# A change to a kernel

A Trainium2 kernel in raw Bass. Each change is traced through the code before it is run; then its result is given, and at the end why.

## The inputs

From the reference program:

~~~python
D_MODEL = 1024
BATCH = 1
SEQ = 512
DEPTH = 1
GRID_W = 64
HEAD_DIM = 64
ATTN_WIDTH = D_MODEL // 2
N_ATTN_HEADS = ATTN_WIDTH // HEAD_DIM
N_KV_HEADS = N_ATTN_HEADS // 4
KV_WIDTH = N_KV_HEADS * HEAD_DIM
SSM_WIDTH = D_MODEL // 2
SSM_HEAD_DIM = 64
SSM_HEADS = SSM_WIDTH // SSM_HEAD_DIM
SSM_GROUPS = 2
SSM_STATE = 128
SSM_CHUNK = 128
CONV_K = 5
XBC_WIDTH = SSM_WIDTH + 2 * SSM_GROUPS * SSM_STATE
D_MIX = ATTN_WIDTH + SSM_WIDTH
IN_SPLITS = (ATTN_WIDTH,
             ATTN_WIDTH + KV_WIDTH,
             ATTN_WIDTH + 2 * KV_WIDTH,
             ATTN_WIDTH + 2 * KV_WIDTH + SSM_WIDTH,
             ATTN_WIDTH + 2 * KV_WIDTH + SSM_WIDTH + XBC_WIDTH)
IN_WIDTH = IN_SPLITS[-1] + 2 * SSM_HEADS
Q_BLOCK = 128
ROPE_THETA = 10000.0
ROPE_AXIS_DIM = HEAD_DIM // 2
N_EXPERTS = 32
TOP_K = 4
D_EXPERT = D_MODEL
SWIGLU_LIMIT = 7.0
SWIGLU_ALPHA = 1.702
MOE_BLOCK = 128
EPS = 1e-6
kernel_name = "hymba_ssd_axial_gqa_moe_encoder"
_drawn_inputs = setup_inputs
def setup_inputs(seed: int = 0) -> dict:
    key = jax.random.key(seed)
    ks = jax.random.split(key, 24)
    f32 = jnp.float32
    nrm = lambda k, shape, s: jax.random.normal(k, shape, f32) * s
    gain = lambda k, shape: 1.0 + 0.02 * jax.random.normal(k, shape, f32)
    dt0 = jnp.exp(jax.random.uniform(ks[7], (DEPTH, 2, SSM_HEADS), f32) * (math.log(0.1) - math.log(0.001)) + math.log(0.001))
    return {
        "x": nrm(ks[0], (BATCH, SEQ, D_MODEL), 1.0),
        "norm_mix": gain(ks[1], (DEPTH, D_MODEL)),
        "w_in": nrm(ks[2], (DEPTH, D_MODEL, IN_WIDTH), D_MODEL ** -0.5),
        "q_norm": gain(ks[3], (DEPTH, HEAD_DIM)),
        "k_norm": gain(ks[4], (DEPTH, HEAD_DIM)),
        "conv_w": nrm(ks[5], (DEPTH, CONV_K, XBC_WIDTH), CONV_K ** -0.5),
        "conv_b": nrm(ks[6], (DEPTH, XBC_WIDTH), 0.02),
        "dt_bias": dt0 + jnp.log(-jnp.expm1(-dt0)),
        "a_log": jnp.log(jax.random.uniform(ks[8], (DEPTH, 2, SSM_HEADS), f32, 1.0, 16.0)),
        "d_skip": gain(ks[9], (DEPTH, SSM_HEADS)),
        "ssm_norm": gain(ks[10], (DEPTH, SSM_WIDTH)),
        "attn_norm": gain(ks[11], (DEPTH, ATTN_WIDTH)),
        "w_out": nrm(ks[12], (DEPTH, D_MIX, D_MODEL), D_MIX ** -0.5),
        "norm_ffn": gain(ks[13], (DEPTH, D_MODEL)),
        "w_router": nrm(ks[14], (DEPTH, D_MODEL, N_EXPERTS), D_MODEL ** -0.5),
        "b_router": nrm(ks[15], (DEPTH, N_EXPERTS), 0.01),
        "w_gate": nrm(ks[16], (DEPTH, N_EXPERTS, D_MODEL, D_EXPERT), D_MODEL ** -0.5),
        "b_gate": nrm(ks[17], (DEPTH, N_EXPERTS, D_EXPERT), 0.01),
        "w_up": nrm(ks[18], (DEPTH, N_EXPERTS, D_MODEL, D_EXPERT), D_MODEL ** -0.5),
        "b_up": nrm(ks[19], (DEPTH, N_EXPERTS, D_EXPERT), 0.01),
        "w_down": nrm(ks[20], (DEPTH, N_EXPERTS, D_EXPERT, D_MODEL), D_EXPERT ** -0.5),
        "b_down": nrm(ks[21], (DEPTH, N_EXPERTS, D_MODEL), 0.01),
    }
def setup_inputs(seed=0):
    import zlib
    import numpy as np
    out = dict(_drawn_inputs(seed))
    spreads = {}
    factors = {'d_skip': 13.317, 'b_router': 2.782, 'b_gate': 8.0, 'b_up': 24.381, 'b_down': 8.0}
    for name, (base, spread) in spreads.items():
        noise = np.random.default_rng([zlib.crc32(name.encode()), seed]).standard_normal(out[name].shape)
        drawn = base * np.exp(spread * noise) if base else spread * noise
        out[name] = __import__('jax').numpy.asarray(drawn.astype(out[name].dtype))
    for name, factor in factors.items():
        out[name] = (out[name] * factor).astype(out[name].dtype)
    return out
~~~

## The kernel

This version passes the check below. Parts that the changes do not touch are left out, as marked.

~~~python
import concourse.bass as bass
from concourse import mybir
from collections import namedtuple
from contextlib import ExitStack
import numpy as np
F32 = mybir.dt.float32
F32R = mybir.dt.float32r
I32 = mybir.dt.int32
U32 = mybir.dt.uint32
ALU = mybir.AluOpType
ACT = mybir.ActivationFunctionType
AX = mybir.AxisListType
P = 128
SEQ, DM = 512, 1024
NT = SEQ // P
# ... lines 16 to 63 left out
Visit = namedtuple("Visit", "n b j G off ring turns units gathers scattered")
# ... lines 65 to 75 left out
def turning_uses():
# ... lines 77 to 79 left out
    (v0,), (v1,) = AT[0], AT[1]
    uses += [("d", v0, 0), ("x", v0, 0), ("x", v0, 1), ("r", v0, 0), ("d", v1, 0), ("r", v1, 0)]
# ... lines 82 to 108 left out
TURNING = turning_uses()
# ... lines 110 to 114 left out
C_LE, C_GE, C_GT, C_LT, C_ID, C_ONE, C_SLOT = (n * P for n in range(7))
# ... lines 116 to 134 left out
C_END = C_SIN + NT * HD
# ... lines 136 to 138 left out
def parameters(inputs):
    def columns(a):
        return a.reshape(-1, P).T
# ... lines 142 to 154 left out
def constants():
# ... lines 156 to 158 left out
    for at, m in ((C_LE, t <= q), (C_GE, t >= q), (C_GT, t > q), (C_LT, t < q), (C_ID, t == q)):
# ... lines 160 to 193 left out
def units():
# ... lines 195 to 223 left out
    return u + ["cum", "cnt", "cnc", "rnk", "prm"]
# ... lines 225 to 235 left out
def hybrid_layer(nc, d, out, hn):
    ctx = ExitStack()
    with ctx:
# ... lines 239 to 252 left out
        const = take(C_END)
        c_le, c_ge, c_gt, c_lt, ident, ones, slot_rank = (const[:, n * P:(n + 1) * P] for n in range(7))
        cos_t = cut(const[:, C_COS:C_SIN], NT, HD)
        sin_t = cut(const[:, C_SIN:C_END], NT, HD)
        eps_c, row_c, tok_c = const[:, C_EPS:C_EPS + 1], const[:, C_ROW:C_ROW + 1], const[:, C_TOK:C_FOLD]
        one_c = ones[:, 0:1]
        fold_c = const[:, C_FOLD:C_COS]
        rep_c, rep64_c, repsp_c = (const[:, n:n + P] for n in (C_REP, C_R64, C_RSP))
        gm_c = const[:, C_GM:C_EPS]
        iota, far_c = const[:, C_IOTA:C_IOTA + NE], const[:, C_FAR:C_TOK]
        q4_c, qb_c, rk_c, cap_c, kcol_c = (const[:, n:n + 1] for n in (C_Q4, C_QB, C_RK, C_CAP, C_KCOL))
        h2_c, hb_c = const[:, C_H2:C_H2 + 1], const[:, C_HB:C_HB + 1]
# ... lines 265 to 319 left out
        nb = [take(2) for _ in range(2)]
# ... lines 321 to 329 left out
        idx_g, idx_w = [take(1) for _ in range(2)], [take(1) for _ in range(2)]
        pay = [cut(take(NT * 2), NT, 2) for _ in range(2)]
        dmask = [cut(take(MAX_GROUPS * 2), MAX_GROUPS, 2) for _ in range(2)]
        sidx = [take(MAX_GROUPS) for _ in range(8)]
        wv = [take(MAX_GROUPS) for _ in range(8)]
# ... lines 335 to 343 left out
        onehot = const[:, 0:NT * P]
# ... lines 345 to 370 left out
        pair = [ctx.enter_context(nc.psum_tensor(f"pair{n}", [P, 1024], F32)) for n in range(4)]
        bank = [pair[n // 2][:, n % 2 * 512:n % 2 * 512 + 512] for n in range(8)]
# ... lines 373 to 378 left out
        def wait_full(eng, u):
            turn, b = where[u]
            eng.wait_ge(psum_full[b], turn + 1)
            return bank[b]
# ... lines 383 to 405 left out
        s_of, s_ofree = sem("attn_full"), sem("attn_taken")
# ... lines 407 to 463 left out
        def visit(v):
            j, g, off = VISITS[v]
            turns = {(k, h): at_turn[k, v, h] for k, vv, h in TURNING if vv == v}
            return Visit(v, v % 2, j, g, off, v % 8, turns, {m: at_unit[m, v] for m in range(3)}, v // 2, scattered[v])
        visit_at = [[visit(v) for v in vs_] for vs_ in AT]
        every_visit = [vi for vs_ in visit_at for vi in vs_]
        def over_visit(q):
            turns, units_ = {}, {}
            for c, u in enumerate(OVER_USES):
                turn, bank_ = divmod(len(TURNING) + c, 2)
                turns[u] = (3 * q + turn, bank_)
# ... lines 475 to 477 left out
            return Visit(q + NV, 0, None, MAX_GROUPS, None, 0, turns, units_, q + (NV + 1) // 2,
# ... lines 479 to 491 left out
        def turn_bank(b):
            return bank[7 - b]
        def wait_turned(eng, use):
            turn, b = use
            eng.wait_ge(s_tfull[b], turn + 1)
            return turn_bank(b)
# ... lines 498 to 549 left out
        def _(sp):
# ... lines 551 to 560 left out
            sp.dma_start(const, d["const"]).then_inc(s_const, 16)
# ... lines 562 to 634 left out
        def _(pool):
# ... lines 636 to 683 left out
            def gather(vi):
                pool.wait_ge(s_idx, vi.n + 1)
                if back := before(vi, 2):
                    wait_turned(pool, back.turns["x", 1])
# ... lines 688 to 737 left out
        def _(act):
# ... lines 739 to 836 left out
            for s in range(STEPS):
# ... lines 838 to 853 left out
                if (i := turn_at(s, RS, 4)) is not None:
                    if i:
                        act.wait_ge(s_ofree, i)
                    copy_out(f"rs{i}", rsT)
                if (i := turn_at(s, RS + 2, 4)) is not None:
                    act.wait_ge(s_ofree, i + 1)
# ... lines 860 to 887 left out
            def take_rows(vi):
# ... lines 889 to 891 left out
                for h in range(2):
                    use = vi.turns["x", h]
# ... lines 894 to 906 left out
            def take_act(vi):
                if back := before(vi, 2):
                    wait_unit(act, back.units[2])
                for h in range(last_part(vi) + 1):
                    use = vi.turns["a", h]
# ... lines 912 to 945 left out
        def _(dve):
# ... lines 947 to 1137 left out
            for s in range(STEPS):
                if (i := turn_at(s, RS + 2, 4)) is not None:
# ... lines 1140 to 1143 left out
                    tt(mixaT[i % 2], cut(bank[7][:, :], NH // 2, P), cut(rsT, NH // 2, P)).then_inc(s_ofree, 1)
# ... lines 1145 to 1224 left out
            def onehots(vi, e, tiles=range(NT)):
                if vi.n:
                    if back := next((w for w in every_visit[vi.n - 1::-1] if (w.off > 0) == (vi.off > 0)), None):
                        wait_turned(dve, back.turns["d", 0])
                onehot_tiles(vi, e, tiles)
                v.tensor_copy(pay[vi.b], payload[:, :, bass.ds(e, 1), :].rearrange("p a b c -> p a (b c)")).then_inc(s_oh, 1)
            def index(vi):
                c = spread(vi)
                use = vi.turns["d", 0]
# ... lines 1234 to 1247 left out
            def places(vi):
                use = vi.turns["r", 0]
# ... lines 1250 to 1269 left out
            def gate(vi, lk):
                if back := before(vi, 2):
                    wait_turned(dve, back.turns["a", last_part(back)])
# ... lines 1273 to 1296 left out
            (v0,), (v1,) = visit_at[0], visit_at[1]
            dve.wait_ge(s_pay, 1)
            onehots(v0, 0, (NT - 1,))
            index(v0)
# ... lines 1301 to 1314 left out
            ps = wait_full(dve, "rnk")
            freed(v.tensor_scalar(out=here, in0=ps[:, 0:NE], scalar1=rk_c, scalar2=None, op0=ALU.is_equal), "rnk")
            wait_taken(dve, "rnk")
# ... lines 1318 to 1326 left out
            ps = wait_full(dve, "prm")
            v.tensor_copy(expert_i.bitcast(I32), ps[:, 0:NE]).then_inc(s_tab, 1)
            freed(v.tensor_copy(cape, ps[:, NE:2 * NE]), "prm")
            wait_taken(dve, "prm")
            dve.wait_ge(s_tab, 1)
            onehots(v1, position_expert(dve, 1))
            places(v0)
# ... lines 1334 to 1341 left out
            link(v.tensor_tensor_scan(out=cume, data0=ones[:, 0:NE], data1=nch, initial=0.0, op0=ALU.mult, op1=ALU.add))
# ... lines 1343 to 1419 left out
        def _(pe):
            T = nc.tensor
            def begin(u):
                turn, b = where[u]
                if turn:
                    pe.wait_ge(psum_free[b], turn)
                return bank[b]
            def end(ins, u):
                ins.then_inc(psum_full[where[u][1]], 1)
            def transposes(u, ins_):
                ps = begin(u)
                for n, a in enumerate(ins_):
                    k = a.shape[0]
                    last = T.transpose(ps[:, n * P:n * P + k], a, ident[0:k, 0:k])
                end(last, u)
            def conv_product(ps, ch, k):
                return T.matmul(ps[:, :], w_in[:, k, XBC0 + ch * P:XBC0 + (ch + 1) * P], hTm[:, k, :],
                                start=(k == 0), stop=(k == KT - 1))
            four = [(ch, begin(f"xb{ch}")) for ch in CHANNELS[:4]]
            for k in range(KT):
                if k == KT - 1:
                    pe.wait_ge(s_rd, NT)
                    ps = begin("rb")
                    end(T.matmul(ps[:, :], ones, rdiag.rearrange("p a b -> p (a b)"), start=True, stop=True), "rb")
# ... lines 1444 to 1449 left out
            ps = begin("dt")
            for kk in range(KT // 4):
                for g in range(4):
                    last = T.matmul(ps[32 * g:32 * g + 32, :], w_in[:, 4 * kk + g, DT0 - 16:INW], hTm[:, 4 * kk + g, :],
                                    start=(kk == 0), stop=(kk == KT // 4 - 1))
            end(last, "dt")
            for n, ch in enumerate(CHANNELS[4:]):
                ps = begin(f"xb{ch}")
# ... lines 1458 to 1460 left out
                if n == 0:
                    wait_taken(pe, "dt")
                    ps = begin("dtr")
                    for t in range(NT):
                        last = T.matmul(ps[:, t * 16:(t + 1) * 16], dtT[:, t * P:(t + 1) * P], fold_c,
                                        start=True, stop=True)
                    end(last, "dtr")
            def project(u, t, a, b, src=None, w=None):
                src, w = (hTm, w_in) if src is None else (src, w)
                ps = begin(u)
                for k in range(KT):
                    last = T.matmul(ps[:, 0:b - a], src[:, k, t * P:(t + 1) * P], w[:, k, a:b],
# ... lines 1473 to 1479 left out
            def decays(c):
                if c == NT:
                    return
                ps = begin(f"cb{c}")
                for g in range(SG):
                    last = T.matmul(ps[:, g * P:(g + 1) * P], xc[:, 4 + g, c * P:(c + 1) * P],
                                    xc[:, 6 + g, c * P:(c + 1) * P], start=True, stop=True)
                end(last, f"cb{c}")
                for di, beyond in (("f", c_gt), ("b", c_lt)):
                    for g in range(SG):
                        u, k = f"sg{c}{di}{g}", k_seg[0]
                        pe.wait_ge(s_sm, k + 1)
                        ps = begin(u)
                        end(T.matmul(ps[:, :], beyond, sm[k % 2].rearrange("p a b -> p (a b)"), start=True, stop=True), u)
# ... lines 1494 to 1499 left out
            ps = cut(begin("cs")[:, 0:NT * 48], NT, 48)
            f, b = da[:, :, 0:SH], da[:, :, SH:2 * SH]
            for n, (m, r) in enumerate(((c_le, f), (c_ge, b), (c_gt, f), (c_lt, b))):
                T.matmul(ps[:, :, n * 8:n * 8 + 8], m, r, start=True, stop=True)
            end(T.matmul(ps[:, :, 32:48], ones, da, start=True, stop=True), "cs")
# ... lines 1505 to 1522 left out
            for c in range(NT):
# ... lines 1524 to 1527 left out
                ps = begin(f"yd{c}")
                xdtf, xdtb, xwf, xwb = xd[c % 2]
                for h in range(SH):
                    g, hh = divmod(h, HPG)
                    o = slice(h * HD, (h + 1) * HD)
                    T.matmul(ps[:, o], gdec[c % 2][g][:, hh, :], xdtf[:, o], start=True, stop=False)
                    last = T.matmul(ps[:, o], gdec[c % 2][2 + g][:, hh, :], xdtb[:, o], start=False, stop=True)
                end(last, f"yd{c}")
                for name, w, has in (("sf", xwf, c < NT - 1), ("sb", xwb, c > 0)):
                    if has:
                        ps = begin(f"{name}{c}")
                        for g in range(SG):
                            last = T.matmul(ps[:, g * GW:(g + 1) * GW], brows[:, c, g * SN:(g + 1) * SN],
                                            w[:, g * GW:(g + 1) * GW], start=True, stop=True)
                        end(last, f"{name}{c}")
            def attend(p):
                i, j = divmod(p, 4)
                if i and j == 0:
                    pe.wait_ge(s_ofree, i)
# ... lines 1547 to 1549 left out
                for kt in range(NT):
                    for h in range(2):
                        last = T.matmul(bank[7][h * HD:(h + 1) * HD, j * P:(j + 1) * P], vs[:, kt, kv * HD:(kv + 1) * HD],
                                        probsT[p % 2 * 2 + h][:, kt, :], start=(kt == 0), stop=(kt == NT - 1))
                last.then_inc(s_of, 1)
            def out_half(u, src, w, h, between=None):
                ps = begin(u)
                for k in range(KT // 2):
                    if between and k in between:
                        between[k]()
                    last = T.matmul(ps[:, :], src[:, k, :], w[:, k, h * 512:h * 512 + 512],
                                    start=(k == 0), stop=(k == KT // 2 - 1))
                end(last, u)
            def attn_squares(t):
                pe.wait_ge(s_sqs, t + 1)
                ps = bank[where[f"an{t}"][1]]
                end(T.matmul(ps[:, 0:1], sqT[:, 0:P], one_c, start=True, stop=True), f"an{t}")
            def before_last_tile():
                pe.wait_ge(s_cnt, NT - 1)
                ps = begin("cue")
                for t in range(NT - 1):
                    for k in range(t + 1):
                        last = T.matmul(ps[:, t * NE:(t + 1) * NE], ones if k < t else c_lt, msk[:, k, :],
# ... lines 1573 to 1576 left out
            for s in range(STEPS):
                if s < NPAIR:
                    i, j = divmod(s, 4)
                    pss = [begin(f"s{s}{h}") for h in "ab"]
                    for h in range(2):
                        r = slice(h * HD, (h + 1) * HD)
                        end(T.matmul(pss[h][:, :], qT[r, j, i * P:(i + 1) * P], kT[r, 2 * j // (NH // NKV), :],
# ... lines 1584 to 1597 left out
                if (c := turn_at(s, YO, 3)) is not None:
                    pe.wait_ge(s_prev, 1)
                    for name, prev, has in (("yf", prevf, c > 0), ("yb", prevb, c < NT - 1)):
                        if has:
                            ps = begin(f"{name}{c}")
                            for g in range(SG):
                                last = T.matmul(ps[:, g * GW:(g + 1) * GW], xc[:, 6 + g, c * P:(c + 1) * P],
# ... lines 1605 to 1611 left out
                if (t := turn_at(s, OP, 4)) is not None:
                    pe.wait_ge(s_ofree, t + 1)
                    pe.wait_ge(s_wog, KT // 2)
                    begin(f"an{t}")
# ... lines 1616 to 1623 left out
                if (t := turn_at(s, LG, 4)) is not None:
                    wait_taken(pe, f"th{t}a")
                    pe.wait_ge(s_wrg, 1)
                    ps = begin(f"lg{t}")
                    for k in range(KT):
                        if k == KT // 2:
                            wait_taken(pe, f"th{t}b")
                        last = T.matmul(ps[:, 0:NE], hrT[:, k, :], wr[:, k, :], start=(k == 0), stop=(k == KT - 1))
                    end(last, f"lg{t}")
            def turning(use):
                turn, b = use
                at_least(pe, s_tfree[b], turn)
                return turn_bank(b)
            def turned(ins, use):
                ins.then_inc(s_tfull[use[1]], 1)
            def dispatch(vi):
                pe.wait_ge(s_oh, vi.n + 1)
                use = vi.turns["d", 0]
                ps = turning(use)
                c = spread(vi)
                buf = cut((onehot_x if vi.off else onehot)[:, 0:NT * c], NT, c)
                for t in range(NT):
                    last = T.matmul(ps[0:c, 0:2], buf[:, t, :], pay[vi.b][:, t, :], start=(t == 0), stop=(t == NT - 1))
                turned(last, use)
            def replicate(vi):
                wait_turn_taken(pe, vi.turns["d", 0])
                use = vi.turns["r", 0]
                ps = turning(use)
                c = spread(vi)
                p, n = pairs(vi), pairs(vi) + singles(vi)
                for a, b, copies in ((0, p, repsp_c if vi.G == 2 else rep64_c), (p, n, rep_c)):
                    if a < b:
                        last = T.matmul(ps[:, 2 * a:2 * b], copies[0:c, :],
                                        dmask[vi.b][0:c, a:b, :].rearrange("p a b -> p (a b)"), start=True, stop=True)
                turned(last, use)
            def kp_rows(ap, blocks):
                return ap.rearrange("p (r i k) -> p r i k", r=blocks, k=KP)
            def turn_rows(vi):
                pe.wait_ge(s_gath[vi.b], 16 * (vi.gathers + 1))
                c = turned_width(vi)
                for h in range(2):
                    use = vi.turns["x", h]
                    ps = turning(use)
                    for k in range(4):
                        r, kk = divmod(4 * h + k, KP)
                        last = T.transpose(ps[:, k * c:(k + 1) * c], kp_rows(hrow[vi.b][0:c, :], PIECES)[:, r, :, kk],
                                           ident[0:c, 0:c])
                    turned(last, use)
            def turn_act(vi):
                pe.wait_ge(s_act_, vi.n + 1)
                for h in range(last_part(vi) + 1):
                    use = vi.turns["a", h]
                    ps = turning(use)
                    rows = kp_rows(ub_b[vi.b][:, 0:vi.G * QW], vi.G)
                    for n in range(min(2, vi.G - 2 * h) * KP):
                        g, kk = divmod(n, KP)
                        last = T.transpose(ps[:, n * P:(n + 1) * P], rows[:, 2 * h + g, :, kk], ident)
                    turned(last, use)
            def product(vi, m, piece, first, last_visit, hooks=None):
                turn, n = vi.units[m]
                at_least(pe, s_ufree[n], turn)
                ps = pair[n]
                c = vi.G * TOK
                if m < 2:
                    for h in range(2):
                        wait_turn_taken(pe, vi.turns["x", h])
                    xT = cut(turned_rows(vi)[:, 0:KT * c], KT, c)
                else:
                    for h in range(last_part(vi) + 1):
                        wait_turn_taken(pe, vi.turns["a", h])
                    aT = [cut(aT_b[vi.b][:, col:col + w], 4, 2, PAIR) if w == HW else
                          cut(aT_b[vi.b][:, col:col + w], 2, NQ, TOK) for _, col, w in part_columns(vi)]
                for r in range(PIECES):
                    pturn, slot = piece(m, r)
                    if first:
                        pe.wait_ge(s_raw[slot], 16 * (pturn + 1))
                    for kk in range(KP):
                        k = r * KP + kk
                        if hooks and k in hooks:
                            hooks[k]()
                        for n_, col, w in part_columns(vi):
                            t0, tn = col * TOK // QW, w * TOK // QW
                            if m < 2:
                                x = xT[:, k, t0:t0 + tn]
                            else:
                                x = aT[n_][:, r % 2 * KP + kk, r // 2, :] if w == HW else aT[n_][:, kk, r, :]
                            for q in range(DM // w):
                                last = T.matmul(ps[q * tn:(q + 1) * tn, col:col + w], x,
                                                pieces[slot][:, kk, q * w:(q + 1) * w],
                                                start=(k == 0 and col % 512 == 0), stop=(k == KT - 1),
                                                skip_group_check=True)
                    if last_visit and r < PIECES - 1:
                        last.then_inc(s_used[slot], 1)
                last.then_inc(s_ufull[n], 1)
                return slot
            def stage(j, m, hooks=None):
                last_slot = None
                for n, vi in enumerate(visit_at[j]):
                    product(vi, m, lambda m, r: at_piece[m, j, r], n == 0, n == len(visit_at[j]) - 1,
                            hooks if n == 0 else None)
# ... lines 1724 to 1735 stand in the diff
            for t in range(NT):
                last = T.matmul(ps[:, 0:NE], ones, msk[:, t, :], start=(t == 0), stop=(t == NT - 1))
            end(last, "cnt")
            ps = begin("cnc")
# ... lines 1740 to 1755 stand in the diff
                use = at_turn[OVER_TABLE]
                ps = turning(use)
                turned(T.matmul(ps[:, 0:2 * IW], ones, rhs2.rearrange("p a b -> p (a b)"), start=True, stop=True), use)
            for j in range(NE + 1):
                if j < NE:
                    during_gate, during_up = {}, {}
                    if j:
                        during_gate[1] = lambda: each(turn_act, visit_at[j - 1])
                    else:
                        during_gate[1] = lambda: replicate(v0)
                        during_gate[2] = lambda: dispatch(v1)
                        during_gate[3] = lambda: replicate(v1)
                        during_up[1] = over_table
                    if j + 2 < NE:
                        during_gate[5] = lambda: each(dispatch, visit_at[j + 2])
                        during_up[6] = lambda: each(replicate, visit_at[j + 2])
                    if j + 1 < NE:
                        during_up[3] = lambda: each(turn_rows, visit_at[j + 1])
                    stage(j, 0, during_gate)
                    stage(j, 1, during_up)
                else:
                    each(turn_act, visit_at[j - 1])
                if j:
                    stage(j - 1, 2)
            pe.wait_ge(s_over, 1)
            def over_steps(q):
                vi = over_visit(q)
                dispatch(vi)
                replicate(vi)
                turn_rows(vi)
                for m in range(3):
                    if m == 2:
                        turn_act(vi)
                    product(vi, m, lambda m, r: over_piece(q, m * PIECES + r), True, True)
            overflow(pe, over_steps)
INPUTS = ["x", "w_in", "w_out", "norm_ffn", "w_router", "w_gate", "b_gate", "w_up", "b_up", "w_down", "b_down"]
def kernel(**inputs):
    import concourse.bacc as bacc
    from concourse.bass_utils import run_bass_kernel_spmd
    nc = bacc.Bacc("TRN2", target_bir_lowering=False, num_devices=1)
    arrays, d = {}, {}
    for name in INPUTS:
        arrays[f"in_{name}"] = np.ascontiguousarray(inputs[name])
    arrays["in_xT"] = np.ascontiguousarray(inputs["x"][0].T)
    arrays["in_par"] = parameters(inputs)
    arrays["in_const"] = constants()
    for name, a in arrays.items():
        d[name[3:]] = nc.dram_tensor(name, a.shape, mybir.dt.from_np(a.dtype), kind="ExternalInput").ap()
    out = nc.dram_tensor("out", (1, SEQ, DM), F32, kind="ExternalOutput").ap()
    hn = nc.dram_tensor("normed_rows", (SEQ, DM), F32, kind="Internal").ap()
    hybrid_layer(nc, d, out, hn)
    r = run_bass_kernel_spmd(nc, [arrays], core_ids=[0])
    return r.results[0]["out"]
~~~

## The check

Each version is built for the chip and then run in the instruction-level simulator with its race detector on. The run must end, and the outputs must be finite and agree with the reference within bounds. A version can fail by a data race, a semaphore race, a deadlock, NaN or inf, wrong values, a read of memory that it has not written, or a refusal by the build. The simulator fills memory that was never written with NaN and refuses most reads of bytes that still belong to an earlier tile.

## Change 1, to the kernel above

~~~diff
--- before.py
+++ after.py
@@ -1724,12 +1724,17 @@
             def each(fn, vs_):
                 for vi in vs_:
                     fn(vi)
+            def keep_clock(ps, n):
+                for _ in range(n):
+                    T.matmul(ps[:, P:512], ones, const[:, C_ID:C_ID + 3 * P], start=True, stop=True)
             ps = begin("cum")
             for t in range(NT - 1):
                 T.matmul(ps[:, 0:NE], ones, msk[:, t, :], start=(t == 0), stop=False)
+            pe.wait_ge(s_ofree, NT)
+            keep_clock(bank[7], 3)
             pe.wait_ge(s_cnt, NT)
             end(T.matmul(ps[:, 0:NE], c_lt, msk[:, NT - 1, :], start=False, stop=True), "cum")
-            pe.wait_ge(s_ofree, NT)
+            keep_clock(bank[7], 2)
             (v0,), (v1,) = visit_at[0], visit_at[1]
             dispatch(v0)
             ps = begin("cnt")
@@ -1740,16 +1745,19 @@
             for t in range(NT):
                 last = T.matmul(ps[0:NE, 0:1], msk[:, t, :], one_c, start=(t == 0), stop=(t == NT - 1))
             end(last, "cnc")
+            ps = begin("rnk")
+            keep_clock(ps, 1)
             pe.wait_ge(s_key, 1)
-            ps = begin("rnk")
             end(T.matmul(ps[:, 0:NE], ones[0:NE, :], less[0:NE, :], start=True, stop=True), "rnk")
+            ps = begin("prm")
+            keep_clock(ps, 2)
             pe.wait_ge(s_prm, 1)
-            ps = begin("prm")
             T.matmul(ps[:, 0:NE], ones[0:NE, :], prow[0:NE, :], start=True, stop=True)
             end(T.matmul(ps[:, NE:2 * NE], ones[0:NE, :], capped[0:NE, :], start=True, stop=True), "prm")
             for b in range(RINGB):
                 turns = sum(1 for _, bb in where.values() if bb == b)
                 pe.wait_ge(psum_free[b], turns)
+            keep_clock(turn_bank(v0.turns["x", 0][1]), 6)
             turn_rows(v0)
             def over_table():
                 pe.wait_ge(s_ovf, 1)
~~~

### Trace

1. The diff, in its order.
 - New helper `keep_clock(ps, n)`: n matmuls into `ps[:, P:512]`, stationary `ones`, moving `const[:, C_ID:C_ID + 3 * P]`, each with start and stop.
 - `pe.wait_ge(s_ofree, NT)` moves from after `cum`'s last matmul to before `s_cnt`. Three matmuls into `bank[7]` follow it, between `cum`'s matmuls for t=0..2 and its last.
 - Two more go into `bank[7]` before `dispatch(v0)`.
 - `begin("rnk")` moves above `s_key`, with one added matmul in its bank. `begin("prm")` moves above `s_prm`, with two.
 - Six go into `turn_bank(v0.turns["x", 0][1])` before `turn_rows(v0)`.

2. Operand legality. C_ID = 4*128 = 512, so the moving operand is const columns 512:896, which are `ident`, `ones` and `slot_rank`: 384 fp32 columns. The output 128:512 is 384 columns wide, 1536 bytes, inside one 2 KiB bank. The contraction has 128 rows and the output 128 partitions. The shapes agree.

3. Who writes those const bytes? They arrive by `sp.dma_start(const, d["const"])`, and PE has used `ident` and `ones` long before this point. Could the DVE overwrite them while PE reads? `onehot = const[:, 0:NT * P]` is columns 0:512 and ends exactly where C_ID begins. `slot_rank`, `ident` and `ones` lie outside it. `ident` and `ones` are read again by `turn_rows` and `over_table`, so they must survive. The allocation of `onehot_x` is not printed. The moving read ends at column 895, and no printed line writes columns 512:895.

4. Moved `s_ofree` wait: can it deadlock? In the STEPS loop, output projection t does `pe.wait_ge(s_ofree, t + 1)`. For t = 3 that is 4 = NT, earlier in PE's own queue. The moved wait is therefore already met when reached.

5. First use of `bank[7]`. `attend` writes it. The DVE reads it in `tt(mixaT[i % 2], cut(bank[7]...` and increments `s_ofree` on that instruction, i = 0..3. The value 4 means the last read has completed. No printed unit of the ring uses bank 7: `attend` uses it by name while ring units run, and the ring loop covers `range(RINGB)`. So `cum`'s bank is another one.

6. Does `start=True` harm the open `cum` group? The Trainium skill's PSUM page says the bits are cleared over the bank holding the output and the quadrants written, and only that bank. `cum` ran start at t=0 and stays open in a ring bank; bank 7's clearing does not touch it. The closing `c_lt` matmul still adds.

7. Two more matmuls in bank 7, then `dispatch(v0)`. `dispatch` writes `ps[0:c, 0:2]` with start at t=0 and its own accumulation to t=3. The fillers come first in PE order, and the TensorE page says MATMULs start and complete in program order. The DVE reads after `s_tfull`, which follows the fillers. No later filler targets bank 7 if step 10 holds.

8. `rnk`. Before: wait s_key, wait psum_free, matmul. After: psum_free, filler, s_key, matmul. No PE increment stands between the two waits in either version, so no cycle is added. `begin` has waited for the bank's previous reader before the filler. Filler columns are 128:512 and the real result is 0:32 with its own start and stop. The `rnk` full increment is only on the real matmul, so the DVE cannot read `ps[:, 0:NE]` while a filler writes. The filler uses 128 rows and the real matmul rows 0:32; both include row group 0, and they are not disjoint row tiles.

9. `prm`: the same form. The DVE may be reading `rnk`'s bank during these two fillers. Is `prm`'s bank the same? If it were, `begin("prm")` would wait for `rnk`'s free. Either case is guarded. The results occupy 0:64, below column 128. The DVE produces `prow` after `rnk`, whose full increment was issued before; no circular wait.

10. The six fillers before `turn_rows(v0)` have no `turning` call. Which bank? `uses +=` places ("d", v0, 0) and ("x", v0, 0) adjacent, and over-visits show turns from `divmod(..., 2)`. Adjacent uses alternate. `dispatch(v0)` runs guarded by `s_ofree`, which concerns bank 7, so d is likely in bank 7 and x half 0 in bank 6. The assignment lines themselves are left out. The DVE's `index(v0)` read of bank 7 does not meet them.

11. Is bank 6 free? The loop `pe.wait_ge(psum_free[b], turns)` waits for every use of every ring bank directly before the fillers. `turn_rows` then writes with transposes in PE order, and its `s_tfull` increment comes after. The fillers' leftover columns are overwritten or never read: half 0 writes its 4*c columns, the same ones its reader takes. No semaphore is incremented by any filler, so all counts stay.

12. Weighing. The riskiest access is the unguarded write to bank 6; the `psum_free` loop closes it, with bank 7 closed by `s_ofree` at NT. No fault was found on the printed lines; the remaining doubt is the unprinted bank map. The forecast is a pass.

Verdict before the run: it passes the check (chance of passing: 91 in 100).

### Result

The version passed the check. It also gave the right result on a Trainium2 chip.

## Why change 1 passed

A near version failed with a data race:

~~~text
PsumBankConflict: PSUM bank conflict (core 0): DVE READ(pair3) and the earlier PE WRITE(pair3) both use PSUM bank 7, partitions 0-31, and nothing orders them: the earlier instruction is PE instruction #818 and engine DVE is only synchronized with PE instructions through #809.
Prior Instruction I-8059 :  PE Matmult out=[dt.float32@pair3_set+640:[[1024, 128], [1, 384]]] in=[dt.float32@rest_set+512:[[20440, 128], [1, 384]], dt.float32@rest_set+640:[[20440, 128], [1, 128]]] start_tensor_calc=True stop_tensor_calc=True tile_size=(128, 128) tile_position=(0, 0) 
[cut]
~~~

From that version to this one:

~~~diff
--- before.py
+++ after.py
@@ -1725,15 +1725,15 @@
                 for vi in vs_:
                     fn(vi)
-            def keep_clock(n):
+            def keep_clock(ps, n):
                 for _ in range(n):
-                    T.matmul(bank[7][:, P:512], ones, const[:, C_ID:C_ID + 3 * P], start=True, stop=True)
+                    T.matmul(ps[:, P:512], ones, const[:, C_ID:C_ID + 3 * P], start=True, stop=True)
             ps = begin("cum")
             for t in range(NT - 1):
                 T.matmul(ps[:, 0:NE], ones, msk[:, t, :], start=(t == 0), stop=False)
             pe.wait_ge(s_ofree, NT)
-            keep_clock(3)
+            keep_clock(bank[7], 3)
             pe.wait_ge(s_cnt, NT)
             end(T.matmul(ps[:, 0:NE], c_lt, msk[:, NT - 1, :], start=False, stop=True), "cum")
-            keep_clock(2)
+            keep_clock(bank[7], 2)
             (v0,), (v1,) = visit_at[0], visit_at[1]
             dispatch(v0)
@@ -1746,17 +1746,17 @@
                 last = T.matmul(ps[0:NE, 0:1], msk[:, t, :], one_c, start=(t == 0), stop=(t == NT - 1))
             end(last, "cnc")
-            keep_clock(1)
+            ps = begin("rnk")
+            keep_clock(ps, 1)
             pe.wait_ge(s_key, 1)
-            ps = begin("rnk")
             end(T.matmul(ps[:, 0:NE], ones[0:NE, :], less[0:NE, :], start=True, stop=True), "rnk")
-            keep_clock(2)
+            ps = begin("prm")
+            keep_clock(ps, 2)
             pe.wait_ge(s_prm, 1)
-            ps = begin("prm")
             T.matmul(ps[:, 0:NE], ones[0:NE, :], prow[0:NE, :], start=True, stop=True)
             end(T.matmul(ps[:, NE:2 * NE], ones[0:NE, :], capped[0:NE, :], start=True, stop=True), "prm")
-            keep_clock(7)
             for b in range(RINGB):
                 turns = sum(1 for _, bb in where.values() if bb == b)
                 pe.wait_ge(psum_free[b], turns)
+            keep_clock(turn_bank(v0.turns["x", 0][1]), 6)
             turn_rows(v0)
             def over_table():
~~~

The easiest place to break is PE filling the wait for the DVE's key after `dispatch(v0)`. That dispatch leaves its result in a turning bank, which the DVE reads in `index(v0)` after `turned(last, use)` signals. The near version then ran `keep_clock(1)` into `bank[7][:, P:512]`, with nothing waiting for that read. The message names a write at `pair3_set+640`, which is bank 7 column 128, and says the DVE is synchronized only through PE #809 while the filler is #818. Four `cnt` matmuls and four `cnc` matmuls between them fit #809 as the last dispatch matmul and #818 as this filler; the DVE read is likely the one in `index(v0)`.

Disjoint columns do not help. The message and the Trainium skill's PSUM page both apply the rule by bank and 32-partition quadrant.

Here `begin("rnk")` and `begin("prm")` come first. Each waits for its own bank's previous reader, the filler goes there, and the full increment is only on the real matmul. The six last fillers follow the `psum_free` loop and use the bank of `("x", v0, 0)`. The bank 7 fillers that remain stand after `pe.wait_ge(s_ofree, NT)` and before `dispatch(v0)`, so its increment covers them.

The trace in hindsight. The forecast was right. Steps 7 and 8 decided it: bank 7 fillers all precede `dispatch(v0)`, the `rnk` and `prm` fillers enter a bank only after `begin`, and the last six, which have no `begin`, come only after the `psum_free` loop (step 11). Steps 10 and 11 rested on left-out lines: the turn assignment, which was inferred from adjacent uses, and the ring's bank range. The clean run settles that the six last fillers meet no unordered reader in this build. The message's `rest_set+512` agrees with step 2's moving operand start. The chip's right result is given separately from the simulator pass.

To carry over. When adding discarded matmuls to fill a PE wait, check for each one that the whole PSUM bank has no reader still pending on another engine, even at other columns; taking the next unit's bank after its `begin` wait meets this.
